# A change to a kernel

A Trainium2 kernel in Tile for eight cores. Each change is traced through the code before it is run; then its result is given, and at the end why.

## The inputs

From the reference program:

~~~python
D_MODEL = 2048
BATCH = 1
SEQ = 1024
DEPTH = 1
D_MIX = D_MODEL
D_CONV = D_MIX // 2
CONV_GROUPS = 8
CONV_WIDTH = 31
D_SSD = D_MIX - D_CONV
SSD_HEAD_DIM = 64
SSD_HEADS = D_SSD // SSD_HEAD_DIM
SSD_GROUPS = 2
SSD_STATE = 128
SSD_CONV_WIDTH = 4
SSD_CHUNK = 128
SSD_XBC = D_SSD + 2 * SSD_GROUPS * SSD_STATE
D_IN_TOTAL = 2 * D_CONV + D_SSD + SSD_XBC + SSD_HEADS
N_EXPERTS = 32
N_EXPERT_GROUPS = 8
EXPERTS_PER_GROUP = N_EXPERTS // N_EXPERT_GROUPS
TOP_K = 2
D_EXPERT = 512
MOE_BLOCK = 128
EPS = 1e-6
kernel_name = "hymba_conformer_ssd_grouped_moe_adaln"
_drawn_inputs = setup_float32
def setup_float32(seed: int = 0) -> dict:
    key = jax.random.key(0)
    ks = jax.random.split(key, 26)
    f32 = jnp.float32
    n = lambda k, s, sc: jax.random.normal(k, s, f32) * sc
    gn = SSD_GROUPS * SSD_STATE
    dt0 = jnp.exp(jax.random.uniform(ks[13], (DEPTH, SSD_HEADS), f32)
                  * (np.log(0.1) - np.log(1e-3)) + np.log(1e-3))
    return {
        "x": n(ks[0], (BATCH, SEQ, D_MODEL), 1.0),
        "c": n(ks[1], (BATCH, D_MODEL), 1.0),
        "w_mod": n(ks[2], (DEPTH, D_MODEL, 6 * D_MODEL), 0.5 * D_MODEL ** -0.5),
        "b_mod": n(ks[3], (DEPTH, 6 * D_MODEL), 0.02),
        "norm1_w": 1.0 + n(ks[4], (DEPTH, D_MODEL), 0.02),
        "w_in": n(ks[5], (DEPTH, D_MODEL, D_IN_TOTAL), D_MODEL ** -0.5),
        "conv_dw_w": n(ks[6], (DEPTH, CONV_WIDTH, D_CONV), CONV_WIDTH ** -0.5),
        "conv_dw_b": n(ks[7], (DEPTH, D_CONV), 0.02),
        "conv_ln_w": 1.0 + n(ks[8], (DEPTH, D_CONV), 0.02),
        "conv_ln_b": n(ks[9], (DEPTH, D_CONV), 0.02),
        "ssd_conv_w": n(ks[10], (DEPTH, SSD_CONV_WIDTH, SSD_XBC), SSD_CONV_WIDTH ** -0.5),
        "ssd_conv_b": n(ks[11], (DEPTH, SSD_XBC), 0.02),
        "a_log": jnp.log(jax.random.uniform(ks[12], (DEPTH, SSD_HEADS), f32, 1.0, 16.0)),
        "dt_bias": dt0 + jnp.log(-jnp.expm1(-dt0)),
        "d_skip": 1.0 + n(ks[14], (DEPTH, SSD_HEADS), 0.02),
        "ssd_norm_w": 1.0 + n(ks[15], (DEPTH, D_SSD), 0.02),
        "w_out": n(ks[16], (DEPTH, D_MIX, D_MODEL), D_MIX ** -0.5),
        "norm2_w": 1.0 + n(ks[17], (DEPTH, D_MODEL), 0.02),
        "w_router": n(ks[18], (D_MODEL, N_EXPERTS), D_MODEL ** -0.5),
        "router_bias": n(ks[19], (N_EXPERTS,), 0.01),
        "w_gate": n(ks[20], (DEPTH, N_EXPERTS, D_MODEL, D_EXPERT), D_MODEL ** -0.5),
        "w_up": n(ks[21], (DEPTH, N_EXPERTS, D_MODEL, D_EXPERT), D_MODEL ** -0.5),
        "w_down": n(ks[22], (DEPTH, N_EXPERTS, D_EXPERT, D_MODEL), D_EXPERT ** -0.5),
        "final_norm_w": 1.0 + n(ks[23], (D_MODEL,), 0.02),
    }
def setup_float32(seed=0):
    import zlib
    import numpy as np
    out = dict(_drawn_inputs(seed))
    spreads = {}
    factors = {'norm1_w': 3.723,
     'conv_dw_b': 13.842,
     'conv_ln_w': 21.635,
     'conv_ln_b': 23.286,
     'ssd_conv_b': 10.229,
     'd_skip': 51.264,
     'ssd_norm_w': 18.681,
     'final_norm_w': 8.13,
     'norm2_w': 4.422}
    for name, (base, spread) in spreads.items():
        noise = np.random.default_rng([zlib.crc32(name.encode()), seed]).standard_normal(out[name].shape)
        drawn = base * np.exp(spread * noise) if base else spread * noise
        out[name] = __import__('jax').numpy.asarray(drawn.astype(out[name].dtype))
    for name, factor in factors.items():
        out[name] = (out[name] * factor).astype(out[name].dtype)
    return out
def setup_inputs():
    return {k: jnp.asarray(v).astype(jnp.bfloat16) for k, v in setup_float32(0).items()}
~~~

## The kernel

This version passes the check below. Parts that the changes do not touch are left out, as marked.

~~~python
from contextlib import ExitStack
import concourse.bass as bass
from concourse import mybir
BF = mybir.dt.bfloat16
FP16 = mybir.dt.float16
F32 = mybir.dt.float32
I32 = mybir.dt.int32
U32 = mybir.dt.uint32
ALU = mybir.AluOpType
AF = mybir.ActivationFunctionType
AX = mybir.AxisListType
ENG = mybir.EngineType
GROUPS = [list(range(8))]
EPS = 1e-6
WS = 64.0
CAP = 512
SYNC = mybir.DependencyInfo(mybir.DependencyClass.Sync, mybir.DependencyReason.DATA)
NOSYNC = mybir.DependencyInfo(mybir.DependencyClass.NoSync, mybir.DependencyReason.DATA)
ALL8 = ("core_a", "core_b", "hbm")
def input_shard_spec():
    return {
        "conv_dw_w": (None, None, ALL8),
# ... lines 23 to 32 left out
def kernel(tc, ins, outs):
    nc = tc.nc
    mult, add, sub = ALU.mult, ALU.add, ALU.subtract
    es = ExitStack()
    cp = es.enter_context(tc.sbuf_pool(name="const", bufs=1))
    ident = cp.tile([128, 128], F32, name="ident")
# ... lines 39 to 41 left out
    identb = cp.tile([128, 128], BF, name="identb")
    nc.vector.tensor_copy(identb[:], ident[:])
    identh = cp.tile([128, 128], FP16, name="identh")
    nc.vector.tensor_copy(identh[:], ident[:])
    ones = cp.tile([128, 128], F32, name="ones")
    nc.vector.memset(ones[:], 1.0)
    onesb = cp.tile([128, 128], BF, name="onesb")
    nc.vector.memset(onesb[:], 1.0)
    upper = cp.tile([128, 128], F32, name="upper")
    nc.gpsimd.affine_select(out=upper[:], in_=ones[:], compare_op=ALU.is_ge, fill=0.0, base=0,
                            pattern=[[1, 128]], channel_multiplier=-1)
    maskadd = cp.tile([128, 128], F32, name="maskadd")
    nc.vector.tensor_scalar(maskadd[:], upper[:], 1.0, 1e30, sub, mult)
    upsb = cp.tile([128, 128], BF, name="upsb")
    nc.vector.tensor_tensor(upsb[:], upper[:], ident[:], sub)
    epst = cp.tile([128, 1], F32, name="epst")
    nc.vector.memset(epst[:], EPS)
    def rsqrt(out, in_, scale):
        nc.scalar.activation(out, in_, AF.Sqrt, bias=epst[:, 0:1], scale=scale)
        nc.vector.reciprocal(out, out)
    mp = es.enter_context(tc.sbuf_pool(name="mp", bufs=1))
    yb = mp.tile([128, 2, 8, 2, 128], BF, name="yb")
    ysq = mp.tile([128, 8, 128], F32, name="ysq")
    dg2 = mp.tile([128, 16, 128], FP16, name="dg2")
    rA = mp.tile([128, 8192], BF, name="rA")
    drp = es.enter_context(tc.tile_pool(name="drp", bufs=1, space=bass.MemoryType.DRAM))
# ... lines 68 to 71 left out
    prm = cp.tile([32, 128], BF, name="prm")
    prn = cp.tile([96, 128], BF, name="prn")
    bmr = cp.tile([96, 128], BF, name="bmr")
# ... lines 75 to 78 left out
    pT = cp.tile([128, 128], F32, name="pT")
    bmT = cp.tile([128, 96], F32, name="bmT")
    mod = cp.tile([128, 96], F32, name="mod")
    modmine = cp.tile([128, 12], F32, name="modmine")
    R = cp.tile([128, 1024], F32, name="R")
    modB = cp.tile([128, 8, 8], F32, name="modB")
    s1 = cp.tile([128, 16], F32, name="s1")
    shl = cp.tile([128, 16, 2], FP16, name="shl")
    chl = cp.tile([128, 16, 2], FP16, name="chl")
    hc = cp.tile([128, 4], BF, name="hc")
    dsk = cp.tile([128, 1], BF, name="dsk")
    dtbb = cp.tile([128, 1], BF, name="dtbb")
    dskf = cp.tile([128, 1], F32, name="dskf")
    wr = cp.tile([128, 16, 32], F32, name="wr")
    NDV, NPE = 27, 11
    dcv = cp.tile([128, NPE, 128], FP16, name="dcv")
    tap = cp.tile([128, 31], F32, name="tap")
    rbb = cp.tile([128, 32], BF, name="rbb")
    rbias = cp.tile([128, 32], F32, name="rbias")
    def small_params(q, pA):
# ... lines 99 to 116 left out
        wrb = pA.tile([128, 16, 32], BF, name="wrb")
# ... lines 118 to 121 left out
    def load(out, in_):
        i = nc.sync.dma_start(out=out, in_=in_)
        if len(chain) >= 3:
            tc.add_manual_dep(i.ins, chain[-3].name, SYNC, reason="bound on bulk loads in flight")
        chain.append(i.ins)
    def load_wo(t, pos, n, i):
        wv = ins["w_out"][0].rearrange("(k p) n -> p k n", p=128)
        v = t[:].rearrange("p (a k n) -> p a k n", a=2, k=8)[:, pos]
        for q in range(2):
            load(v[:, 4 * q:4 * q + 4, :], wv[:, 8 * i + 4 * q:8 * i + 4 * q + 4, n * 512:(n + 1) * 512])
        wos[n, i] = v
    def load_wgu(t, g):
        t = t[:].rearrange("p (i e k n) -> p i e k n", i=2, e=2, k=16)
        for i, nm in enumerate(("w_gate", "w_up")):
            for e in range(2):
                load(t[:, i, e, :, :], ins[nm][0, bass.ds(ex0 + (4 * g + e), 1)].rearrange("o (p k) n -> (o p) k n", p=128))
        return t
    def load_wd(t, g2_):
        t = t[:].rearrange("p (g i n) -> p g i n", g=2, i=2)
        for gg in range(2):
            for i in range(2):
                load(t[:, gg, i, :], ins["w_down"][0, bass.ds(ex0 + ((2 * g2_ + gg) * 4 + i), 1)].rearrange("o p n -> (o p) n"))
        return t
    def ring(pool):
        return pool.tile([128, 8192], BF, name="ring")
    es2 = ExitStack()
    lp = es2.enter_context(tc.sbuf_pool(name="long", bufs=1, side="right"))
    upad = lp.tile([128, 30 + 1024], F32, name="upad")
    zs = lp.tile([128, 1024], F32, name="zs")
    xsp = lp.tile([128, 3 + 1024], F32, name="xsp")
    bdp = lp.tile([66, 3 + 1024], F32, name="bdp")
    dta = lp.tile([128, 8, 2], F32, name="dta")
    for t, n in ((upad, 30), (xsp, 3), (bdp, 3)):
        nc.gpsimd.memset(t[:, 0:n], 0.0)
    dtr = lp.tile([128, 8, 2], F32, name="dtr")
    acc = [lp.tile([128, 1024 - 512 * i], F32, name=f"acc{i}") for i in range(2)]
    uh = lp.tile([128, 542], FP16, name="uh")
    ul = lp.tile([128, 542], FP16, name="ul")
    def short_conv(t, src, P, wcol, bcol, h):
        c = slice(512 * h, 512 * h + 512)
        nc.vector.tensor_scalar(t[:, c], src[:P, 512 * h:512 * h + 512], pT[:P, wcol:wcol + 1], pT[:P, bcol:bcol + 1],
                                mult, add)
        for j in range(1, 4):
            nc.vector.scalar_tensor_tensor(t[:, c], src[:P, 512 * h + j:512 * h + j + 512],
                                           pT[:P, wcol + j:wcol + j + 1], t[:, c], mult, add)
        nc.scalar.activation(t[:, c], t[:, c], AF.Silu)
    def conv_taps(hh):
        c = slice(hh * 512, hh * 512 + 512)
        for j in range(31):
# ... lines 171 to 181 left out
            else:
                up = lp.tile([128, 512], F32, name="up", bufs=2)
                nc.scalar.activation(up[:], u, AF.Copy, scale=tap[:, j:j + 1])
                nc.gpsimd.tensor_tensor(acc[1][:], up[:], acc[1][:], add)
    bcd = drp.tile([8 * 64, 1024], F32, name="bcd")
    esV = ExitStack()
    psV = esV.enter_context(tc.psum_pool(name="psV", bufs=1))
    bcs = lp.tile([64, 1024], F32, name="bcs")
    esP = ExitStack()
    pA = esP.enter_context(tc.sbuf_pool(name="pA", bufs=1))
    if True:
        xT = [rA[:].rearrange("p (k n) -> p k n", k=16), pA.tile([128, 16, 512], BF, name="xT1")[:]]
        NW = 592
        whi = pA.tile([128, 16, NW], FP16, name="whi")
        wlo = pA.tile([128, 16, NW], FP16, name="wlo")
        raws = []
        with tc.sbuf_pool(name="pA2", bufs=1, side="right") as pA2, tc.psum_pool(name="ps0", bufs=1) as ps0:
            tp = ps0.tile([128, 128], BF, name="tp", tag="m", bufs=1)
            nc.tensor.transpose(tp[:, :32], prm[:, :], identb[:32, :32])
            nc.vector.tensor_copy(pT[:, 0:32], tp[:, :32])
            cact = cp.tile([128, 16], F32, name="cact")
# ... lines 203 to 205 left out
            def matvec(pool, psm, ncol, colfn, base):
                nj = ncol // 128
                wm = ins["w_mod"][0].rearrange("(k p) n -> p k n", p=128)
                for i in range(4 * (ncol // 512)):
                    nk = 4 * 512 // ncol
                    st = pool.tile([128, nk, ncol], BF, name="stg", tag="stg", bufs=3)
# ... lines 212 to 218 left out
            ss = cp.tile([128, 8], F32, name="ss")
# ... lines 220 to 222 left out
            def x_load(t):
                xst[t] = pA2.tile([128, 2048], BF, name="stx", tag="stx", bufs=4)
                nc.sync.dma_start(out=xst[t][:], in_=xr[t])
            def x_transpose(t):
                for hf in range(2):
                    tpx = ps0.tile([128, 8, 128], BF, name="tpx", tag="tr", bufs=2)
                    for k in range(8):
                        kt = 8 * hf + k
                        nc.tensor.transpose(tpx[:, k, :], xst[t][:, kt * 128:(kt + 1) * 128], identb[:])
                    nc.vector.tensor_copy(xT[t // 4][:, 8 * hf:8 * hf + 8, (t % 4) * 128:(t % 4 + 1) * 128], tpx[:])
            def x_square(t):
                nc.scalar.activation(sqj, xst[t][:], AF.Square, accum_out=ss[:, t:t + 1])
            psm = ps0.tile([128, 8, 2], F32, name="psm", tag="m", bufs=1)
# ... lines 236 to 239 left out
            modA = cp.tile([128, 8, 4], F32, name="modA")
            with tc.collective(replica_groups=GROUPS, shared_outs=[modA[:]], sems=1) as cc:
                (recv,) = cc.sems
                inc = cc.remote_dma_broadcast_einops(modA[:], modmine[:, 0:4], remote_sem=recv,
                                                     repeat="R p f -> S p R f")
                cc.wait_inc(recv, inc, acquire=[modA[:]])
            tp2 = ps0.tile([128, 128], BF, name="tp2", tag="m", bufs=1)
            nc.tensor.transpose(tp2[:, :96], bmr[:, :], identb[:96, :96])
# ... lines 248 to 258 left out
            def load_raw(i):
                raw = pA2.tile([128, 4, 578], BF, name="raw", bufs=4)
                for k in range(4):
                    nc.sync.dma_start(
                        out=raw[:, k, 0:512].rearrange("p (j n) -> p j n", n=128),
                        in_=wi[:, 4 * i + k, 0:4096].rearrange("p (j n) -> p j n", j=4)[:, :, bass.ds(spid * 128, 128)])
                ksl = slice(4 * i, 4 * i + 4)
                nc.sync.dma_start(out=raw[:, :, 512:576], in_=wi[:, ksl, bass.ds(bc_off + 4096, 64)])
                nc.sync.dma_start(out=raw[:, :, 576:578], in_=wi[:, ksl, bass.ds(spid * 2 + 4608, 2)])
                raws.append(raw)
# ... lines 269 to 283 left out
            rstd = cp.tile([128, 8], F32, name="rstd")
            rsqrt(rstd[:], ss[:], 1.0 / 2048)
            for t in range(8):
                if t % 4 == 0:
                    psR = ps0.tile([128, 512], F32, name="psR", tag="tr", bufs=2)
                dg = pA2.tile([128, 128], F32, name="dg", bufs=2)
# ... lines 290 to 293 left out
            tp3 = ps0.tile([128, 128], BF, name="tp3", tag="m", bufs=1)
# ... lines 295 to 299 left out
            MC = [slice(0, 128), slice(128, 256), slice(256, 384), slice(384, 512), slice(512, 578)]
            sm = ps0.tile([128, 512], F32, name="sm", tag="m", bufs=1)
            sm2 = ps0.tile([128, 512], F32, name="sm2", tag="tr", bufs=2)
            psb = sm[:, 0:10].rearrange("p (m c) -> p m c", c=2)
            bias = cp.tile([128, 5], F32, name="bias")
            hbias = cp.tile([128, 1], F32, name="hbias")
            def mm_hi(ps, m, kt, h):
                nc.tensor.matmul(ps[:MC[m].stop - MC[m].start, :], whi[:, kt, MC[m]], xT[h][:, kt, :],
                                 start=(kt == 0), stop=False)
            def mm_lo(ps, m, kt, h):
                nc.tensor.matmul(ps[:MC[m].stop - MC[m].start, :], wlo[:, kt, MC[m]], xT[h][:, kt, :],
                                 start=False, stop=(kt == 15))
            def evac(h, ps, m):
                cs = slice(h * 512, (h + 1) * 512)
                P = 66 if m == 4 else 128
                tmp = pA.tile([128, 512], F32, name="tmp", bufs=2)
                nc.vector.tensor_tensor(tmp[:P], ps[:P], R[:P, cs], mult)
                b = bias[:P, m:m + 1]
                if m == 1:
                    sg = pA.tile([128, 512], F32, name="sg", bufs=2)
                    nc.scalar.activation(sg[:], tmp[:], AF.Tanh, bias=hbias[:, 0:1], scale=0.5)
                    evac.sg = sg
                elif m == 0:
                    a = pA.tile([128, 512], F32, name="af", bufs=1)
# ... lines 324 to 332 left out
            pst = {m: (psV.tile([128, 512], F32, name="pq", tag="A", bufs=2) if i < 2 else
                       ps0.tile([128, 512], F32, name="pp", bufs=3)) for i, m in enumerate(order)}
# ... lines 335 to 353 left out
            with tc.collective(replica_groups=GROUPS, shared_outs=[modB[:]], sems=1) as cc:
                (recv,) = cc.sems
                inc = cc.remote_dma_broadcast_einops(modB[:], modmine[:, 4:12], remote_sem=recv,
                                                     repeat="R p f -> S p R f")
                cc.wait_inc(recv, inc, acquire=[modB[:]])
            nc.vector.tensor_tensor(mod[:, 32:96], modB[:].rearrange("p a b -> p (a b)"), bmT[:, 32:96], add)
    def proj1(ms):
        for m in ms:
            ps = psV.tile([128, 512], F32, name="pq", tag="A", bufs=2)
            for kt in range(16):
                mm_hi(ps, m, kt, 1)
            for kk in range(16):
                mm_lo(ps, m, kk, 1)
            evac(1, ps, m)
# ... lines 368 to 371 left out
    with tc.collective(replica_groups=GROUPS, shared_outs=[bcd[:, :]], sems=1) as cc:
        (recv,) = cc.sems
        inc = cc.remote_dma_broadcast_einops(bcd[:, :].rearrange("(r p) f -> r p f", r=8), bcs[:],
                                             remote_sem=recv, repeat="R p f -> S R p f", strict_dest=False)
        cc.wait_inc(recv, inc, acquire=[bcd[:, :]])
    psdt = psV.tile([128, 8, 2], F32, name="psdt", tag="A", bufs=2)
    for t in range(8):
# ... lines 379 to 381 left out
    bvd = drp.tile([48, 128], F32, name="bvd")
    bv = mp.tile([128, 48], F32, name="bv")
# ... lines 384 to 386 left out
    tpv = psV.tile([128, 128], F32, name="tpv", tag="A", bufs=2)
    nc.tensor.transpose(tpv[:48, :], bv[:], ident[:])
    bvr = mp.tile([48, 128], F32, name="bvr")
    nc.vector.tensor_copy(bvr[:], tpv[:48, :])
    nc.sync.dma_start(out=bvd[:, :], in_=bvr[:])
    wrs = mp.tile([128, 16, 32], F32, name="wrs")
    nc.vector.tensor_tensor(wrs[:], wr[:], bv[:, 16:32].unsqueeze(2).to_broadcast([128, 16, 32]), mult)
    psh = psV.tile([128, 32], F32, name="psh", tag="A", bufs=2)
    for k in range(16):
        nc.tensor.matmul(psh[:], bv[:, 32 + k:33 + k].to_broadcast([128, 128]), wr[:, k, :], start=(k == 0), stop=(k == 15))
    lsh = mp.tile([128, 32], F32, name="lsh")
    nc.vector.tensor_copy(lsh[:], psh[:])
    sqr = mp.tile([128, 8, 1], F32, name="sqr")
    rg = mp.tile([128, 2], F32, name="rg")
    A2A = "R p h S f -> S p R h f"
    with tc.sbuf_pool(name="pB", bufs=1, side="right") as pB, tc.psum_pool(name="ps2", bufs=1) as ps2:
        BC = [pB.tile([128, 1024], F32, name=f"bc{i}") for i in range(2)]
        for i in range(2):
            nc.sync.dma_start(out=BC[i][:], in_=bcd[bass.ds(grp_off * 2 + 128 * i, 128), :])
        dt = pB.tile([128, 8, 2], F32, name="dt")
# ... lines 407 to 411 left out
        na = pB.tile([128, 2], F32, name="na")
        nc.scalar.activation(na[:], hc[:, 0:2], AF.Exp)
        da = pB.tile([128, 8, 2], F32, name="da")
        for h in range(2):
            nc.vector.tensor_scalar(da[:, :, h], dt[:, :, h], na[:, h:h + 1], -1.0, mult, mult)
        cs = pB.tile([128, 8, 2], F32, name="cs")
        pcs = ps2.tile([128, 16], F32, name="pcs", tag="B", bufs=3)
        nc.tensor.matmul(pcs[:], upper[:], da[:].rearrange("p a b -> p (a b)"), start=True, stop=True)
        nc.vector.tensor_copy(cs[:].rearrange("p a b -> p (a b)"), pcs[:])
        L = []
        E = []
        clast = pB.tile([128, 8, 2], F32, name="clast")
        for h in range(2):
            pb_ = ps2.tile([128, 8, 128], F32, name="csb", tag="B", bufs=3)
# ... lines 426 to 428 left out
            l_ = pB.tile([128, 8, 128], F32, name=f"L{h}")
# ... lines 430 to 432 left out
            e_ = pB.tile([128, 1024], F32, name=f"E{h}")
# ... lines 434 to 437 left out
        dts = pB.tile([128, 8, 2], F32, name="dts")
# ... lines 439 to 441 left out
        cdk = pB.tile([128, 8, 2], F32, name="cdk")
        nc.scalar.activation(cdk[:], clast[:], AF.Exp)
        xs = pB.tile([128, 1024], F32, name="xs")
        for h in range(2):
            short_conv(xs, xsp, 128, 32 + 58, 32 + 66, h)
        ptx = ps2.tile([128, 8, 128], F32, name="ptx", tag="B", bufs=3)
        for t in range(8):
            nc.tensor.transpose(ptx[:, t, :], xs[:, t * 128:(t + 1) * 128], ident[:])
        xd = pB.tile([128, 8, 2, 64], F32, name="xd")
        xdd = pB.tile([128, 8, 2, 64], F32, name="xdd")
# ... lines 452 to 454 left out
        ptb = ps2.tile([128, 8, 128], F32, name="ptb", tag="B", bufs=3)
        for t in range(8):
            nc.tensor.transpose(ptb[:, t, :], BC[0][:, t * 128:(t + 1) * 128], ident[:])
        btok = pB.tile([128, 8, 128], F32, name="btok")
        nc.scalar.copy(btok[:], ptb[:])
        pS = ps2.tile([128, 8, 128], F32, name="pS", tag="B", bufs=3)
# ... lines 461 to 463 left out
        H = pB.tile([128, 8, 128], F32, name="H")
# ... lines 465 to 469 left out
        pCB = ps2.tile([128, 8, 128], F32, name="pCB", tag="B", bufs=3)
# ... lines 471 to 473 left out
        py = ps2.tile([128, 8, 128], F32, name="py", tag="B", bufs=3)
# ... lines 475 to 489 left out
        ysd = pB.tile([128, 2, 8, 128], BF, name="ysd")
        yv = [ysd[:, i].rearrange("p a b -> p (a b)") for i in range(2)]
        sqx = pB.tile([128, 1024], F32, name="sqx")
        nc.scalar.activation(sqx[:], xs[:], AF.Square)
        psq = ps2.tile([128, 8, 1], F32, name="psq", tag="B", bufs=3)
# ... lines 495 to 498 left out
        sqs = pB.tile([128, 8, 1], F32, name="sqs")
        nc.vector.tensor_copy(sqs[:], psq[:])
        nc.vector.scalar_tensor_tensor(yv[1].bitcast(FP16), xs[:], pT[:, 48:49], yv[0], mult, sub)
        with tc.collective(replica_groups=GROUPS, shared_outs=[yb[:, 0], sqr[:]], sems=2) as cc:
            r0, r1 = cc.sems
            inc0 = cc.remote_dma_broadcast_einops(yb[:, 0], ysd[:], remote_sem=r0, rearrange=A2A)
            inc1 = cc.remote_dma_broadcast_einops(sqr[:], sqs[:], remote_sem=r1, rearrange="R P S F -> S P R F")
            cc.wait_inc(r0, inc0, acquire=[yb[:, 0]])
            cc.wait_inc(r1, inc1, acquire=[sqr[:]])
    nc.vector.tensor_reduce(rg[:], sqr[:].rearrange("p (g r) o -> p g (r o)", g=2), AX.X, add)
    rsqrt(rg[:], rg[:], 1.0 / 512)
    esW = ExitStack()
    ringB = esW.enter_context(tc.sbuf_pool(name="ringB", bufs=3))
# ... lines 512 to 518 left out
    onesm = pV.tile([128, 128], F32, name="onesm")
    nc.vector.memset(onesm[:], 1.0 / 128)
    ycd = pV.tile([128, 2, 8, 128], BF, name="ycd")
# ... lines 522 to 524 left out
    pcv = psV.tile([128, 512], F32, name="pcv", tag="A", bufs=2)
    conv_taps(1)
    H2 = range(2)
    uc = [pV.tile([128, 512], F32, name=f"uc{h}") for h in H2]
    sq = [pV.tile([128, 512], F32, name=f"sq{h}") for h in H2]
    for h in H2:
        nc.vector.tensor_tensor(uc[h][:], acc[0][:, h * 512:h * 512 + 512], pcv[:] if h else acc[1][:], add)
        pm = psV.tile([128, 512], F32, name="pm", tag="A", bufs=2)
# ... lines 533 to 535 left out
        pvv = psV.tile([128, 512], F32, name="pvv", tag="A", bufs=2)
# ... lines 537 to 546 left out
    with tc.collective(replica_groups=GROUPS, shared_outs=[yb[:, 1]], sems=1) as cc:
        (recv,) = cc.sems
        inc = cc.remote_dma_broadcast_einops(yb[:, 1], ycd[:], remote_sem=recv, rearrange=A2A)
        cc.wait_inc(recv, inc, acquire=[yb[:, 1]])
    h2all = drp.tile([1024, 2048], BF, name="h2all")
    x1all = drp.tile([1024, 2048], BF, name="x1all")
    gidall = mp.tile([128, 8, 5], F32, name="gidall")
    gid = mp.tile([128, 5], F32, name="gid")
    x1r = ysq[:].rearrange("p a b -> p (a b)").bitcast(BF)
    iot8 = mp.tile([128, 8], F32, name="iot8")
    tri = mp.tile([128, 4, 4], F32, name="tri")
    i128 = mp.tile([128, 128], FP16, name="i128")
    tok = mp.tile([128, 8], F32, name="tok")
# ... lines 560 to 566 left out
    selc = mp.tile([32, 2, 8], FP16, name="selc")
# ... lines 568 to 570 left out
    tg = mp.tile([128, 8, 5], F32, name="tg")
    nc.vector.tensor_copy(tg[:, :, 0], tok[:])
    with tc.sbuf_pool(name="pC", bufs=1, side="right", reuse_waits="tile") as pC, tc.psum_pool(name="ps3", bufs=1) as ps3:
        bvb = [pC.tile([128, 2048], F32, name=f"bvb{i}") for i in range(3)]
# ... lines 575 to 577 left out
        xo = pC.tile([128, 2048], BF, name="xo")
        load(xo[:], ins["x"][0, bass.ds(spid * 128, 128), :])
        x1 = pC.tile([128, 2048], F32, name="x1")
        junk = pC.tile([128, 512], F32, name="junk")
        s2 = pC.tile([128, 4], F32, name="s2")
        st2 = pC.tile([128, 1], F32, name="st2")
        def wo_mm(n, ks, i):
            ps = ps3.tile([128, 512], F32, name="mx", bufs=4)
            for j, k in enumerate(ks):
                yk = yb[:, i, k % 8]
                nc.tensor.matmul(ps[:], yk[:, 0, :], wos[n, k // 8][:, k % 8, :], start=(j == 0), stop=False)
                wo_mm.last = nc.tensor.matmul(ps[:], yk[:, 1, :].bitcast(FP16), wos[n, k // 8][:, k % 8, :], start=False, stop=(k == ks[-1]))
            return ps
        for n in range(4):
# ... lines 592 to 595 left out
            if n == 0:
                tc.add_manual_dep(stat.ins, wo_mm.last.ins.name, NOSYNC, reason="order on the tensor engine")
            nc.vector.scalar_tensor_tensor(x1[:, c], p1[:], rg[:, 1:2], x1[:, c], mult, add)
        plg = ps3.tile([128, 32], F32, name="plg", bufs=1)
        for n in range(4):
# ... lines 601 to 606 left out
            tph = ps3.tile([128, 4, 128], F32, name="tph", tag="m", bufs=1)
            for k in range(4):
                nc.tensor.transpose(tph[:, k, :], x1[:, (4 * n + k) * 128:(4 * n + k + 1) * 128], ident[:])
            x1T = pC.tile([128, 4, 128], F32, name="x1T", bufs=2)
# ... lines 611 to 616 left out
        sc = pC.tile([128, 8, 4], F32, name="sc")
        scf = sc[:].rearrange("p a b -> p (a b)")
        nc.vector.scalar_tensor_tensor(scf, plg[:], st2[:, 0:1], lsh[:], mult, add)
        rows = pC.tile([128, 2048], BF, name="rows")
        def h2_rows(i):
            for n in (2 * i, 2 * i + 1):
                c = slice(512 * n, 512 * n + 512)
                h2 = pC.tile([128, 512], F32, name="h2", bufs=2)
                q = nc.vector.scalar_tensor_tensor(h2[:], x1[:, c], st2[:, 0:1], bvb[1][:, c], mult, mult)
                if i == 1:
                    tc.add_manual_dep(q.ins, routed.ins.name, NOSYNC, reason="routing first")
                nc.vector.tensor_tensor(rows[:, c], h2[:], bvb[2][:, c], add)
        h2_rows(0)
        sel = pC.tile([128, 8, 4], F32, name="sel")
        self_ = sel[:].rearrange("p a b -> p (a b)")
        nc.scalar.activation(scf, scf, AF.Exp, scale=-1.0)
# ... lines 633 to 635 left out
        hi2 = pC.tile([128, 8, 2], F32, name="hi2")
        lo2 = pC.tile([128, 8, 2], F32, name="lo2")
        nc.vector.tensor_tensor(hi2[:], sel[:, :, 0:2], sel[:, :, 2:4], ALU.max)
        nc.vector.tensor_tensor(lo2[:], sel[:, :, 0:2], sel[:, :, 2:4], ALU.min)
        m1 = pC.tile([128, 8], F32, name="m1")
        m2 = pC.tile([128, 8], F32, name="m2")
        t2 = pC.tile([128, 8], F32, name="t2")
# ... lines 643 to 647 left out
        gmx = pC.tile([128, 1], F32, name="gmx")
        nc.vector.tensor_reduce(gmx[:], m1[:], AX.X, ALU.max)
        ne = pC.tile([128, 8], F32, name="ne")
# ... lines 651 to 653 left out
        goh = pC.tile([128, 8], F32, name="goh")
        nc.vector.tensor_scalar(goh[:], iot8[:], gid[:, 0:1], None, ALU.is_equal)
        vals = pC.tile([128, 2, 4], F32, name="vals")
        tmpg = pC.tile([128, 8, 4], F32, name="tmpg")
# ... lines 658 to 660 left out
        gt = pC.tile([128, 4, 4], F32, name="gt")
        eq = pC.tile([128, 4, 4], F32, name="eq")
# ... lines 663 to 668 left out
        rk = pC.tile([128, 4], F32, name="rk")
        nc.vector.tensor_reduce(rk[:], gt[:], AX.X, add)
        gw = pC.tile([128, 4], F32, name="gw")
        nc.vector.scalar_tensor_tensor(gw[:], rk[:], 1.5, vals[:, 1, :], ALU.is_lt, mult)
        gs = pC.tile([128, 1], F32, name="gs")
# ... lines 674 to 681 left out
        with tc.collective(replica_groups=GROUPS, shared_outs=[gidall[:], h2all[:, :]], sems=3) as cc:
            r0, r1, r2 = cc.sems
            def send_rows(i, r):
                return cc.remote_dma_broadcast_einops(hv[:, :, 1024 * i:1024 * i + 1024], rows[:, 1024 * i:1024 * i + 1024],
                                                      remote_sem=r, repeat="R p f -> S R p f", strict_dest=False)
            inc1 = send_rows(0, r1)
            inc = cc.remote_dma_broadcast_einops(gidall[:], gid[:], remote_sem=r0, repeat="R p f -> S p R f")
            inc2 = send_rows(1, r2)
            cc.wait_inc(r0, inc, acquire=[gidall[:]])
            cc.wait_inc(r1, inc1, acquire=[h2all[:, 0:1024]])
            cc.wait_inc(r2, inc2, acquire=[h2all[:, 1024:2048]])
    esC.close()
    esV.close()
    es2.close()
    lst = mp.tile([128, 8], U32, name="lst")
    own = mp.tile([128, 1], U32, name="own")
    seg = mp.tile([128, 20], I32, name="seg")
    ringC = esW.enter_context(tc.sbuf_pool(name="ringC", bufs=1, reuse_waits="tile"))
    ringD = esW.enter_context(tc.sbuf_pool(name="ringD", bufs=1, reuse_waits="tile"))
    wgt = [rA if p is None else ring(p) for p in (ringC, None, ringB, ringB, ringB, ringD, ringC, ringB)]
    wgu = [load_wgu(t, g) for g, t in enumerate(wgt)]
    dmp = es.enter_context(tc.sbuf_pool(name="moe_h", bufs=1, side="right"))
    hbg = dmp.tile([128, 8, 2, CAP], BF, name="hbg")
    stgs = [dmp.tile([128, 8, CAP], BF, name=f"stage{i}") for i in range(2)]
# ... lines 706 to 708 left out
    HsT = pD.tile([128, 17 * 1024], BF, name="HsT")
    HsV = HsT[:, 0:16 * 1024].rearrange("p (k n) -> p k n", k=16)
# ... lines 711 to 713 left out
    sgm = [pD.tile([128, CAP], F32, name=f"sgm{i}") for i in range(2)]
    psu = [psU.tile([128, CAP], F32, name=f"up{i}") for i in range(4)]
# ... lines 716 to 718 left out
    with tc.psum_pool(name="ps4", bufs=1) as ps4:
        oh = pI.tile([128, 8, 8], BF, name="oh")
        i8 = iot8[:].unsqueeze(1).to_broadcast([128, 8, 8])
        nc.vector.tensor_tensor(oh[:], i8, gidall[:, :, 0:1].to_broadcast([128, 8, 8]), ALU.is_equal)
        olt = pI.tile([128, 8, 8], BF, name="olt")
        nc.vector.tensor_tensor(olt[:], gidall[:, :, 0:1].to_broadcast([128, 8, 8]), i8, ALU.is_lt)
        px = ps4.tile([128, 8, 8], F32, name="px", tag="m", bufs=1)
        nc.tensor.matmul(px[:], upsb[:], oh[:], start=True, stop=False, skip_group_check=True)
        pn = ps4.tile([128, 2, 8], F32, name="pn", tag="w", bufs=1)
# ... lines 728 to 733 left out
        d3 = pI.tile([128, 8, 8], F32, name="d3")
        nc.vector.tensor_tensor(d3[:], px[:], oh[:], mult)
        dst = pI.tile([128, 8], F32, name="dst")
# ... lines 737 to 741 left out
        NO = pI.tile([128, 2, 8], F32, name="NO")
        di = pI.tile([128, 8], I32, name="di")
        dhl = pI.tile([128, 2, 8], I32, name="dhl")
# ... lines 745 to 747 left out
        fhl = pI.tile([128, 2, 8], FP16, name="fhl")
        nc.vector.tensor_copy(fhl[:], dhl[:])
        At = pI.tile([128, 8, 128], FP16, name="At")
        nc.vector.tensor_tensor(At[:], i128[:].unsqueeze(1).to_broadcast([128, 8, 128]),
                                fhl[:, 1, :].unsqueeze(2).to_broadcast([128, 8, 128]), ALU.is_equal)
        ohh = pI.tile([128, 8, 8], FP16, name="ohh")
        nc.vector.tensor_tensor(ohh[:], i8, fhl[:, 0, :].unsqueeze(2).to_broadcast([128, 8, 8]), ALU.is_equal)
        nc.vector.tensor_copy(tg[:, :, 1:5], gidall[:, :, 1:5])
        Bt = pI.tile([128, 8, 5, 8], FP16, name="Bt")
        nc.vector.tensor_tensor(Bt[:], ohh[:].unsqueeze(2).to_broadcast([128, 8, 5, 8]),
                                tg[:].unsqueeze(3).to_broadcast([128, 8, 5, 8]), mult)
        pl = ps4.tile([128, 5, 8], F32, name="pl", tag="m", bufs=1)
# ... lines 760 to 763 left out
        gwS = pI.tile([128, 8, 4], FP16, name="gwS")
        nc.vector.tensor_copy(gwS[:].rearrange("p h e -> p e h"), pl[:, 1:5, :])
        nc.vector.tensor_copy(NO[:], pn[:])
        N, O = NO[:, 0, :], NO[:, 1, :]
# ... lines 768 to 770 left out
        for c in range(8):
            gr = hbg[:, 2 * (c % 4):2 * (c % 4) + 2].rearrange("p a b c -> p (a b c)")
            gather = nc.gpsimd.indirect_dma_start(out=gr, out_offset=None, in_=h2all[:, :],
                                                  in_offset=bass.IndirectOffsetOnAxis(ap=lst[:, c:c + 1], axis=0))
            gv = gr.rearrange("p (a k) -> p k a", k=16)
            for hf in range(2):
                tpr = ps4.tile([128, 8, 128], BF, name="tpg", tag="t", bufs=2)
                for k in range(8):
                    nc.tensor.transpose(tpr[:, k, :], gv[:, 8 * hf + k, :], identb[:])
                eng = nc.vector.tensor_copy if hf else nc.scalar.copy
                eng(HsV[:, 8 * hf:8 * hf + 8, c * 128:(c + 1) * 128], tpr[:])
        tpw = ps4.tile([32, 128], FP16, name="tpw", tag="m", bufs=1)
        nc.tensor.transpose(tpw[:], gwS[:].rearrange("p h e -> p (h e)"), identh[:])
        gwT = pI.tile([32, 128], FP16, name="gwT")
        nc.vector.tensor_copy(gwT[:], tpw[:])
        for i in range(2):
            for hh in range(2):
                pw = ps4.tile([128, 4, 128], F32, name="pw", tag="w", bufs=1)
# ... lines 789 to 792 left out
        ovf = pI.tile([128, 8], F32, name="ovf")
        ov4 = pI.tile([128, 4], F32, name="ov4")
        ovt = pI.tile([128, 8], F32, name="ovt")
# ... lines 796 to 804 left out
    def val(col, engines, lo, hi_):
        return nc.values_load(seg[0:1, col:col + 1], engines=engines, min_val=lo, max_val=hi_,
                              skip_runtime_bounds_check_because=why)
    def set_shape(col, idx):
        regs = []
        for e, en in ((nc.tensor, ENG.PE), (nc.scalar, ENG.Activation), (nc.vector, ENG.DVE)):
            n = val(col, (en,), 1, CAP)
            rs = [e.shape_register(idx), e.shape_register(idx + 8)]
            e.move_shape([rs[0]], [[(1, n)]])
            if en != ENG.PE:
                e.move_shape([rs[1]], [[(1, n), (CAP, 2)]])
            regs.append(rs)
        return regs
# ... lines 818 to 821 left out
    psg = {}
    def stage(off, hf):
        win = HsT[:, bass.ds(off + 8192 * hf, 8192)].rearrange("p (k n) -> p k n", k=8)
        return nc.vector.tensor_copy(stgs[hf][:], win[:, :, 0:CAP])
    def gate_up(g, hf):
        rp = regs[g][0][0]
        if hf == 0:
            psg[g] = [psG.tile([128, CAP], F32, name="gt", bufs=4) for _ in range(2)]
        for i in range(2):
            for pr in range(2):
                ps = psg[g][pr] if i == 0 else psu[2 * (g % 2) + pr]
                for k in range(8):
                    nc.tensor.matmul(ps[:].shape_from_register(rp), wgu[g][:, i, pr, 8 * hf + k, :],
                                     stgs[hf][:, k, :].shape_from_register(rp),
                                     start=(hf == 0 and k == 0), stop=(hf == 1 and k == 7))
    def hidden_a(g):
        ra = regs[g][1][0]
        for pr in range(2):
            nc.scalar.activation(sgm[pr][:].shape_from_register(ra), psg[g][pr][:].shape_from_register(ra), AF.Silu)
            p = nc.gpsimd.tensor_tensor(hbg[:, g, pr, :], sgm[pr][:], gwb[:, pr, bass.ds(poffs[g], CAP)], mult)
        for m in (2 * g, 2 * g + 1):
            d = nc.gpsimd.tensor_scalar(dg2[:, m, :], ident[:], mod[:, 80 + m:81 + m], None, mult)
            tc.add_manual_dep(d.ins, p.ins.name, NOSYNC, reason="not before the hidden activations")
    def hidden_b(g):
        return [nc.vector.tensor_tensor(hbg[:, g, pr, :], hbg[:, g, pr, :], psu[2 * (g % 2) + pr][:], mult) for pr in range(2)]
    if True:
        with tc.collective(replica_groups=GROUPS, shared_outs=[x1all[:, :]], sems=1) as cc:
# ... lines 849 to 853 left out
            for g in range(8):
                gate_up(g, 0)
                s0 = stage(offs[g + 1], 0) if g < 7 else None
                hb = hidden_b(g - 1) if g else []
                if s0 is not None:
                    for h_ in hb:
                        tc.add_manual_dep(h_.ins, s0.ins.name, NOSYNC, reason="the next stage first")
                gate_up(g, 1)
                if g < 7:
                    s1_ = stage(offs[g + 1], 1)
                    for h_ in hb:
                        tc.add_manual_dep(s1_.ins, h_.ins.name, NOSYNC, reason="in this order")
                hidden_a(g)
            hidden_b(7)
            cc.wait_inc(recv, inc, acquire=[x1all[:, :]])
        wds = [load_wd(rA if p is None else ring(p), g) for g, p in enumerate((None, ringB, ringB, ringD))]
        yo = wgt[6][:].rearrange("p (m n) -> p m n", m=16)
        ooff = val(19, (ENG.DVE,), 0, 1024)
        flag = nc.values_load(seg[0:1, 16:17], min_val=0, max_val=1, skip_runtime_bounds_check_because=why)
        with tc.If(flag > 0):
            og = val(17, (ENG.SP,), 0, 7)
            wt = wgt[7][:].rearrange("p (i e k n) -> p i e k n", i=2, e=2, k=16)
            for i, nm in enumerate(("w_gate", "w_up")):
                for e in range(2):
                    nc.sync.dma_start(out=wt[:, i, e, :, :],
                                      in_=ins[nm][0, bass.ds(ex0 + (4 * og + e), 1)].rearrange("o (p k) n -> (o p) k n", p=128))
            for hf in range(2):
                win = HsT[:, bass.ds(ooff + 8192 * hf, 8192)].rearrange("p (k n) -> p k n", k=8)
                nc.vector.tensor_copy(stgs[hf][:], win[:, :, 0:CAP])
# ... lines 883 to 895 left out
            for m in range(16):
                for i in range(2):
                    nc.tensor.matmul(psu[m % 4][:], wdo[:, i, m * 128:(m + 1) * 128], hbo[:, i, :], start=(i == 0), stop=(i == 1))
                nc.vector.tensor_copy(yo[:, m, :], psu[m % 4][:])
    esA.close()
    pF = es.enter_context(tc.sbuf_pool(name="pF", bufs=1, side="right"))
    yR = [pF.tile([128, 8, 4, 128], BF, name="yR", bufs=2) for _ in range(4)]
    xg = R[:].bitcast(BF)
    nc.gpsimd.indirect_dma_start(out=xg, out_offset=None, in_=x1all[:, :],
                                 in_offset=bass.IndirectOffsetOnAxis(ap=own[:, 0:1], axis=0))
    fwb = x1r
    nc.sync.dma_start(out=fwb, in_=ins["final_norm_w"][:].unsqueeze(0).to_broadcast([128, 2048]))
    sf = pF.tile([128, 4], F32, name="sf")
    tf = yb[:].rearrange("p a b c d -> p (a b c d)").bitcast(F32)
    junk = wrs[:].rearrange("p a b -> p (a b)")
    yss = [stgs[i // 2][:, 4 * (i % 2):4 * (i % 2) + 4, :] for i in range(4)]
    with tc.sbuf_pool(name="pEB", bufs=1, side="right") as pEB, tc.psum_pool(name="psE2", bufs=1) as psE2:
        def down(b):
            yT = pEB.tile([128, 4, 1024 + CAP], BF, name="yT", bufs=2)
            nc.vector.tensor_copy(yT[:, :, bass.ds(ooff, CAP)], yo[:, 4 * b:4 * b + 4, :])
            for g in range(8):
                rp, ra2 = regs[g][0][0], regs[g][1][1]
                ys = yss[g % 4]
                wd = wds[g // 2][:, g % 2]
                for j in range(2):
                    ps = psE2.tile([128, 2, CAP], F32, name="dn", bufs=3)
                    for jj in range(2):
                        m = 4 * b + 2 * j + jj
                        for i in range(2):
                            nc.tensor.matmul(ps[:, jj, :].shape_from_register(rp), wd[:, i, m * 128:(m + 1) * 128],
                                             hbg[:, g, i, :].shape_from_register(rp), start=(i == 0), stop=(i == 1))
                    nc.scalar.activation(ys[:, 2 * j:2 * j + 2, :].shape_from_register(ra2),
                                         ps[:].shape_from_register(ra2), AF.Copy)
                nc.vector.tensor_copy(yT[:, :, bass.ds(offs[g], CAP)], ys)
            return yT
        def total(b):
            pf = psE2.tile([128, 4, 128], F32, name="pf", bufs=2)
            for k in range(4):
                for r in range(8):
                    nc.tensor.matmul(pf[:, k, :], yR[b][:, r, k, :], dg2[:, 4 * b + k, :], start=(r == 0), stop=(r == 7),
                                     skip_group_check=True)
            c = slice(512 * b, 512 * b + 512)
            nc.vector.tensor_tensor(tf[:, c], pf[:].rearrange("p a b -> p (a b)"), xg[:, c], add)
            nc.scalar.activation(junk, tf[:, c], AF.Square, accum_out=sf[:, b:b + 1])
        for b in range(4):
            yT = down(b)
            with tc.collective(replica_groups=GROUPS, shared_outs=[yR[b][:]], sems=1) as cc:
                (recv,) = cc.sems
                inc = cc.remote_dma_broadcast_einops(yR[b][:], yT[:, :, 0:1024], remote_sem=recv,
                                                     rearrange="R p m (S l) -> S p R m l")
                cc.wait_inc(recv, inc, acquire=[yR[b][:]])
            if b:
                total(b - 1)
        total(3)
    esW.close()
    with tc.sbuf_pool(name="pG", bufs=1, side="right") as pG:
        st = pG.tile([128, 1], F32, name="st")
        nc.vector.tensor_reduce(st[:], sf[:], AX.X, add)
        rsqrt(st[:], st[:], 1.0 / 2048)
        orow = pG.tile([128, 2048], BF, name="orow")
        nc.vector.scalar_tensor_tensor(orow[:], tf, st[:, 0:1], fwb, mult, mult)
        oall = pG.tile([128, 8, 2048], BF, name="oall")
        with tc.collective(replica_groups=GROUPS, shared_outs=[oall[:]], sems=1) as cc:
            (recv,) = cc.sems
            inc = cc.remote_dma_broadcast_einops(oall[:], orow[:], remote_sem=recv, repeat="R p f -> S p R f")
            cc.wait_inc(recv, inc, acquire=[oall[:]])
        prev = []
        for c in range(8):
            i = nc.gpsimd.indirect_dma_start(out=outs[0][0], out_offset=bass.IndirectOffsetOnAxis(ap=lst[:, c:c + 1], axis=0),
                                             in_=oall[:, c, :], in_offset=None)
            for p in prev:
                tc.declare_no_dep(i.ins, p.ins.name, reason="disjoint rows of the output")
            prev.append(i)
    es.close()
~~~

## The check

Each version is built for the chip and then run in the instruction-level simulator with its race detector on. The run must end, and the outputs must be finite and agree with the reference within bounds. A version can fail by a data race, a semaphore race, a deadlock, NaN or inf, wrong values, a read of memory that it has not written, or a refusal by the build. The simulator fills memory that was never written with NaN and refuses most reads of bytes that still belong to an earlier tile. Tile gives a tile its slot at its first write; tiles of one tag take their slots in the order in which the code first writes them, while other ready work may be reordered; a deadlock over slots is found when the kernel is built.

## Change 1, to the kernel above

~~~diff
--- before.py
+++ after.py
@@ -778,7 +778,9 @@
                 for k in range(8):
                     nc.tensor.transpose(tpr[:, k, :], gv[:, 8 * hf + k, :], identb[:])
                 eng = nc.vector.tensor_copy if hf else nc.scalar.copy
-                eng(HsV[:, 8 * hf:8 * hf + 8, c * 128:(c + 1) * 128], tpr[:])
+                last = eng(HsV[:, 8 * hf:8 * hf + 8, c * 128:(c + 1) * 128], tpr[:])
+        i = nc.vector.tensor_copy(x1r[:, 0:1], x1r[:, 0:1])
+        tc.add_manual_dep(i.ins, last.ins.name, NOSYNC, reason="the gathers go first")
         tpw = ps4.tile([32, 128], FP16, name="tpw", tag="m", bufs=1)
         nc.tensor.transpose(tpw[:], gwS[:].rearrange("p h e -> p (h e)"), identh[:])
         gwT = pI.tile([32, 128], FP16, name="gwT")
@@ -866,7 +868,8 @@
                 hidden_a(g)
             hidden_b(7)
             cc.wait_inc(recv, inc, acquire=[x1all[:, :]])
-        wds = [load_wd(rA if p is None else ring(p), g) for g, p in enumerate((None, ringB, ringB, ringD))]
+        wdt = [rA if p is None else ring(p) for p in (None, ringB, ringB, ringD)]
+        wds = [load_wd(t, g) for g, t in enumerate(wdt)]
         yo = wgt[6][:].rearrange("p (m n) -> p m n", m=16)
         ooff = val(19, (ENG.DVE,), 0, 1024)
         flag = nc.values_load(seg[0:1, 16:17], min_val=0, max_val=1, skip_runtime_bounds_check_because=why)
@@ -906,7 +909,7 @@
     fwb = x1r
     nc.sync.dma_start(out=fwb, in_=ins["final_norm_w"][:].unsqueeze(0).to_broadcast([128, 2048]))
     sf = pF.tile([128, 4], F32, name="sf")
-    tf = yb[:].rearrange("p a b c d -> p (a b c d)").bitcast(F32)
+    ybf = yb[:].rearrange("p a b c d -> p (a b c d)")
     junk = wrs[:].rearrange("p a b -> p (a b)")
     yss = [stgs[i // 2][:, 4 * (i % 2):4 * (i % 2) + 4, :] for i in range(4)]
     with tc.sbuf_pool(name="pEB", bufs=1, side="right") as pEB, tc.psum_pool(name="psE2", bufs=1) as psE2:
@@ -934,36 +937,59 @@
                 for r in range(8):
                     nc.tensor.matmul(pf[:, k, :], yR[b][:, r, k, :], dg2[:, 4 * b + k, :], start=(r == 0), stop=(r == 7),
                                      skip_group_check=True)
-            c = slice(512 * b, 512 * b + 512)
-            nc.vector.tensor_tensor(tf[:, c], pf[:].rearrange("p a b -> p (a b)"), xg[:, c], add)
-            nc.scalar.activation(junk, tf[:, c], AF.Square, accum_out=sf[:, b:b + 1])
+            t = ybf[:, 1024 * (b % 2):1024 * (b % 2) + 1024].bitcast(F32)
+            nc.vector.tensor_tensor(t, pf[:].rearrange("p a b -> p (a b)"), xg[:, 512 * b:512 * b + 512], add)
+            nc.vector.tensor_tensor(pay[b], t, fwb[:, 512 * b:512 * b + 512], mult)
+            nc.scalar.activation(junk, t, AF.Square, accum_out=sf[:, b:b + 1])
+        def send_total(cc, b, sem):
+            src, dstv = (pay[b], oq[b]) if b < 3 else (pay3, oq3)
+            return cc.remote_dma_broadcast_einops(dstv, src, remote_sem=sem, repeat="R p f -> S p R f")
+        pay3 = ybf[:, 2048:2562]
+        pay = [At[:].rearrange("p a b -> p (a b)").bitcast(BF)[:, 0:512], At[:].rearrange("p a b -> p (a b)").bitcast(BF)[:, 512:1024],
+               ybf[:, 3072:3584], pay3[:, 0:512]]
+        o01 = wgt[7][:].rearrange("p (b r n) -> p b r n", b=2, r=8)
+        oq2 = rA[:, 0:4096].rearrange("p (r n) -> p r n", r=8)
+        oq3 = wdt[3][:, 0:8 * 514].rearrange("p (r n) -> p r n", r=8)
+        oq = [o01[:, 0], o01[:, 1], oq2]
         for b in range(4):
             yT = down(b)
-            with tc.collective(replica_groups=GROUPS, shared_outs=[yR[b][:]], sems=1) as cc:
-                (recv,) = cc.sems
-                inc = cc.remote_dma_broadcast_einops(yR[b][:], yT[:, :, 0:1024], remote_sem=recv,
+            souts = [yR[b][:]] + ([oq[b - 2]] if b > 1 else []) + ([oq[2]] if b == 3 else [])
+            with tc.collective(replica_groups=GROUPS, shared_outs=souts, sems=len(souts)) as cc:
+                inc = cc.remote_dma_broadcast_einops(yR[b][:], yT[:, :, 0:1024], remote_sem=cc.sems[0],
                                                      rearrange="R p m (S l) -> S p R m l")
-                cc.wait_inc(recv, inc, acquire=[yR[b][:]])
-            if b:
+                if b > 1:
+                    incs = [send_total(cc, b - 2, cc.sems[1])]
+                if b == 3:
+                    total(2)
+                    incs.append(send_total(cc, 2, cc.sems[2]))
+                cc.wait_inc(cc.sems[0], inc, acquire=[yR[b][:]])
+                if b > 1:
+                    for k, n in enumerate(incs):
+                        cc.wait_inc(cc.sems[1 + k], n, acquire=[souts[1 + k]])
+            if 0 < b < 3:
                 total(b - 1)
         total(3)
-    esW.close()
-    with tc.sbuf_pool(name="pG", bufs=1, side="right") as pG:
-        st = pG.tile([128, 1], F32, name="st")
-        nc.vector.tensor_reduce(st[:], sf[:], AX.X, add)
-        rsqrt(st[:], st[:], 1.0 / 2048)
-        orow = pG.tile([128, 2048], BF, name="orow")
-        nc.vector.scalar_tensor_tensor(orow[:], tf, st[:, 0:1], fwb, mult, mult)
-        oall = pG.tile([128, 8, 2048], BF, name="oall")
-        with tc.collective(replica_groups=GROUPS, shared_outs=[oall[:]], sems=1) as cc:
+        sft = pF.tile([128, 1], F32, name="sft")
+        nc.vector.tensor_reduce(sft[:], sf[:], AX.X, add)
+        nc.vector.tensor_copy(pay3[:, 512:513], sft[:])
+        nc.vector.tensor_tensor(pay3[:, 513:514], sft[:], pay3[:, 512:513], sub)
+        with tc.collective(replica_groups=GROUPS, shared_outs=[oq3], sems=1) as cc:
             (recv,) = cc.sems
-            inc = cc.remote_dma_broadcast_einops(oall[:], orow[:], remote_sem=recv, repeat="R p f -> S p R f")
-            cc.wait_inc(recv, inc, acquire=[oall[:]])
+            inc = send_total(cc, 3, recv)
+            cc.wait_inc(recv, inc, acquire=[oq3])
+        rst = pF.tile([128, 8], F32, name="rst")
+        nc.vector.tensor_tensor(rst[:], oq3[:, :, 512], oq3[:, :, 513], add)
+        rsqrt(rst[:], rst[:], 1.0 / 2048)
         prev = []
         for c in range(8):
+            orow = wdt[1 + c // 4][:, 2048 * (c % 4):2048 * (c % 4) + 2048]
+            nc.vector.tensor_scalar(orow[:, 0:1024].rearrange("p (b n) -> p b n", b=2), o01[:, :, c, :], rst[:, c:c + 1], None, mult)
+            nc.vector.tensor_scalar(orow[:, 1024:1536], oq2[:, c, :], rst[:, c:c + 1], None, mult)
+            nc.scalar.activation(orow[:, 1536:2048], oq3[:, c, 0:512], AF.Copy, scale=rst[:, c:c + 1])
             i = nc.gpsimd.indirect_dma_start(out=outs[0][0], out_offset=bass.IndirectOffsetOnAxis(ap=lst[:, c:c + 1], axis=0),
-                                             in_=oall[:, c, :], in_offset=None)
+                                             in_=orow, in_offset=None)
             for p in prev:
                 tc.declare_no_dep(i.ins, p.ins.name, reason="disjoint rows of the output")
             prev.append(i)
+    esW.close()
     es.close()
~~~

### Trace

1. Hunks in order.
 - ps4 block: `last` names each evacuation of a gathered tile. A one-element DVE `tensor_copy` of `x1r[:, 0:1]` onto itself gets a NOSYNC edge after `last`.
 - `wds`: the four tiles are collected in `wdt` first, then loaded.
 - `tf` becomes `ybf`, a bf16 view of `yb`.
 - `total(b)`: an fp32 scratch `t` in `ybf`, a weighted bf16 copy into `pay[b]`, and the square sum into `sf`.
 - New views: `pay3`, `pay`, `o01`, `oq2`, `oq3`, `oq` over `At`, `ybf`, `wgt[7]`, `rA`, `wdt[3]`.
 - The `b` loop: collectives 2 and 3 carry extra shared outputs and semaphores; `total(2)` moves inside collective 3.
 - Tail: `pG` is gone, `sft` and `rst` come from `pF`, row sums travel in `oq3`, rows are scaled into `wdt[1]` and `wdt[2]`, and `esW.close()` moves to the end.

2. The added copy. At c=7, hf=1 the code takes `eng = nc.vector.tensor_copy if hf`, so `last` is on DVE, as is the new copy. The NOSYNC edge therefore orders two instructions of one in-order queue. Can it close a cycle? `last` depends on a gather of `h2all` rows through `lst`, neither of which reads `x1r`. The copy reads and writes one bf16 element in SBUF, legal on DVE. The writer of `x1r` and the sender of `x1all` lie in omitted lines; the copy only puts a tracked read and write between them. The rebound name `i` is reassigned by the following `for i in range(2)`. No cycle is visible.

3. Slots of the ring. First writes in `ringB` (3 buffers): wgt[2] slot 0, wgt[3] slot 1, wgt[4] slot 2, wgt[7] slot 0, wdt[1] slot 1, wdt[2] slot 2. The split of the comprehension keeps the load order rA, ringB, ringB, ringD, since slots come at first write. Is wgt[7] still owned when `o01` uses it? No seventh ringB tile follows, so slot 0 stays wgt[7]'s. `ringD` holds wgt[5], then wdt[3]; wdt[3] is its last. `yo` in wgt[6] (ringC) is not touched.

4. Ranges. `yb` has 2·8·2·128 = 4096 bf16. `t` is 0:1024 for even b and 1024:2048 for odd b, each 512 fp32. `pay3` is 2048:2562 and `pay[2]` is 3072:3584, all disjoint. `At` is 8·128 = 1024 two-byte elements, split into `pay[0]` and `pay[1]`. `o01` is 2·8·512 = 8192, exactly a ring tile. `oq2` takes 4096 of rA's 8192; `oq3` takes 8·514 = 4112 of wdt[3]'s 8192. In `total(2)`, `t` overwrites the columns of `total(0)`; its readers are the DVE multiply and ACT square, tracked accesses.

5. Is `At` alive in `total(0)`? It is a tile of `pI`. `pI` is bound in omitted lines, and not by the printed `with tc.psum_pool(name="ps4", bufs=1) as ps4:`, so leaving that block does not close it. `esA.close()` comes before `pF`; whether `pI` belongs to `esA` is not printed. If it did, `pay[0]` would be written into a tile of a closed pool. The printed lines show no close of `pI`, so this remains a risk and not a finding. The earlier readers of `At` (in the omitted matmuls) precede the write, so for a live pool the WAR is tracked.

6. The loop by hand.
 - b=0: souts = [yR[0]], one semaphore, no total.
 - b=1: [yR[1]], then `total(0)` writes `pay[0]`.
 - b=2: [yR[2], oq[0]], two semaphores; `send_total(cc, 0, cc.sems[1])`, `incs` of length 1, waited as sems[1] with acquire souts[1] = oq[0]. Then `total(1)`.
 - b=3: [yR[3], oq[1], oq[2]], three semaphores; it sends `pay[1]` on sems[1], runs `total(2)`, sends `pay[2]` on sems[2], and waits all three with the matching views.
 - After: `total(3)` fills `pay3[:, 0:512]`.

 Within each collective each semaphore has one send and one wait, so none of its waits can be met by the increments of another of its sends.

7. Does `total(2)` inside collective 3 hang? It needs yR[2], acquired in collective 2, `dg2`, `xg` and `fwb`. It needs nothing received in collective 3. yR has 2 buffers: yR[3] takes yR[1]'s slot, last read by `total(1)` at b=2, already issued. yR[2] takes yR[0]'s slot, released after `total(0)` at b=1. The send of `pay[2]` waits for DVE work that can proceed. No circular wait follows.

8. May a peer write live bytes? `oq2` is rA 0:4096, which is wds[0] with gg=0, i.e. expert g=0; `down(0)` to `down(3)` all read it. It is shared only in collective 3, after `down(3)`. Being listed in `shared_outs`, it is acquired against earlier accesses before peers write. `oq3` covers g=6 and 16 columns of g=7 in wds[3], shared only after the loop. `o01` was last used by gate_up(7) and the `tc.If` block, both before b=0. All three close on program position and the shared-output listing.

9. PSUM: `dn` is 2 banks × 3 and `pf` is 1 bank × 2, eight in all, as before. The four `pf[:, k, :]` groups in one bank run one after another, so no later `start` interrupts an open sum; the Trainium skill's page on PSUM gives the bank-wide clearing that would otherwise matter.

10. New operands. `total`: DVE takes `t` (fp32) and `fwb` (bf16, 512 columns), both in SBUF. `fwb` is loaded by DMA after `xg`'s gather is issued, and its read is tracked. DVE writes `pay3[:, 512:513]` and `[:, 513:514]`, bf16 at even byte addresses; the Trainium skill's SBUF page asks only element alignment. The bitcasts to F32 start at 0 and 2048 bytes within the tile, multiples of 4. `activation(..., AF.Copy, scale=rst[:, c:c+1])` has the per-partition scale form already used with `tap`.

11. Values. `sft` sums the four `sf` columns over 2048 features. High part = bf16(sft), low part = bf16(sft − high); their sum keeps about 16 bits. `oq3[:, :, 512]` is [128, 8] with step 514, one column per core. `rsqrt` scales by 1/2048 and adds EPS, as removed. Output = bf16(t·fw)·rstd: one additional bf16 rounding relative to `orow` before, about 2^-9 relative. Are columns in order? `o01[:, :, c, :]` gives features 0:1024, `oq2` 1024:1536, `oq3` 1536:2048, each from core c, paired with `rst[:, c]` and `lst[:, c]`. That matches the removed `oall[:, c, :]`.

12. Tail buffers. `orow` for c=0..3 is four disjoint 2048-column quarters of wdt[1]; c=4..7 the same in wdt[2]. Their last readers are `down(3)` matmuls for g=2..5, ordered by tile tracking. No quarter is reused, so no scatter's source is overwritten. The three writes per row precede its scatter as RAW. `declare_no_dep` covers scatters to different rows only. `esW.close()` now follows these uses. `sft` and `rst` add 32 bytes each to `pF`, while `pG`'s 36 KiB-plus vanishes; tiles are added late to `mp` and `lp` likewise. The removed waits were those of `oall`; `wait_inc` on oq[0], oq[1], oq[2] and oq3 replaces them.

13. Weighing. No certain fault appears in the printed lines. The riskiest new access is the write of `pay[0]` into `At`, which rests on the unseen lifetime of `pI`. The remote writes into reused weights are next; `souts` with `acquire=[souts[1 + k]]` closes them. The forecast is a pass.

Verdict before the run: it passes the check (chance of passing: 75 in 100).

### Result

The version passed the check.

## Why change 1 passed

A near version produced NaN or inf:

~~~text
concourse.bass_interp.WorkerFailure: Worker process crashed during simulation: 1 (exit code 1), 2 (exit code 1), 6 (exit code 1), 7 (exit code 1), 8 (exit code 1)
Worker 1 raised bass_rust.NonfiniteError: yb_121 has 1 nan elements, 0.0015199416342412452%
(The other workers' errors are in this exception's `raised`, and on stderr.)
~~~

From that version to this one:

~~~diff
--- before.py
+++ after.py
@@ -970,5 +970,8 @@
                 total(b - 1)
         total(3)
-        nc.vector.tensor_reduce(pay3[:, 512:514].bitcast(F32), sf[:], AX.X, add)
+        sft = pF.tile([128, 1], F32, name="sft")
+        nc.vector.tensor_reduce(sft[:], sf[:], AX.X, add)
+        nc.vector.tensor_copy(pay3[:, 512:513], sft[:])
+        nc.vector.tensor_tensor(pay3[:, 513:514], sft[:], pay3[:, 512:513], sub)
         with tc.collective(replica_groups=GROUPS, shared_outs=[oq3], sems=1) as cc:
             (recv,) = cc.sems
@@ -976,5 +979,5 @@
             cc.wait_inc(recv, inc, acquire=[oq3])
         rst = pF.tile([128, 8], F32, name="rst")
-        nc.vector.tensor_copy(rst[:], oq3[:, :, 512:514].bitcast(F32).rearrange("p r n -> p (r n)"))
+        nc.vector.tensor_tensor(rst[:], oq3[:, :, 512], oq3[:, :, 513], add)
         rsqrt(rst[:], rst[:], 1.0 / 2048)
         prev = []
~~~

The place most likely to break is the row sum, an fp32 value that travels inside the bf16 payload `pay3`. These lines keep it right:

`nc.vector.tensor_copy(pay3[:, 512:513], sft[:])`
`nc.vector.tensor_tensor(pay3[:, 513:514], sft[:], pay3[:, 512:513], sub)`

Both columns become real bf16 numbers, a rounded value and its remainder, which the receiver adds.

The near version wrote the raw fp32 bits through `pay3[:, 512:514].bitcast(F32)`. Read as bf16, the half that holds the low 16 bits is arbitrary. It is a NaN when its eight exponent bits are all ones and its mantissa is nonzero.

The message fits: `yb_121 has 1 nan elements` at 0.00152%, and 1/(128·514) = 1/65792 = 0.00152%, exactly the size of `pay3`, a view of `yb`. The check likely fired at the broadcast of `pay3`; the message does not name the instruction.

The rule comes from the message: finiteness is judged in the dtype of the view. A copy that only moves those bytes would leave the fp32 value intact; that is not run on a chip.

The reuse of weight tiles holds too: `oq2` and `oq3` are shared only after the `down` calls that read those bytes, and `acquire=` makes later reads wait.

The trace in hindsight. The forecast was right. Step 11 comes nearest to the deciding lines: it describes the high and low bf16 parts and about 16 kept bits. It treats them as a precision matter and does not say that raw fp32 bits in this payload can read as NaN. Three details are loose, and no conclusion turns on them. Steps 1 and 2 call the added copy one element, but `x1r[:, 0:1]` is one element in each of 128 partitions. Step 8 calls `g=0` an expert, but `load_wd` puts two experts of group 0 in that half of the tile. Step 3 numbers the `ringB` slots from wgt[2], although left-out lines may take `ringB` tiles earlier; its conclusion does not need these numbers. Recounted: 128·514 = 65792 elements in `pay3`; 4112 − 4096 = 16 columns of g=7 in step 8; 32768 + 4096 + 32 bytes for `pG` in step 12. Step 5 rested on a left-out line, the one that binds `pI`; the pass settles for this checker that `At` could still be written. Step 2 also left the writer of `x1r` unseen.

To carry over. When a change packs an fp32 value into a bf16 payload, check whether any half of its bits is read as bf16; a split into a rounded value and a remainder stays finite where a bitcast may not.
